# A change to a kernel

A Trainium2 kernel in raw Bass. Each change is traced through the code before it is run; then its result is given, and at the end why.

## The inputs

From the reference program:

~~~python
D_MODEL = 2048
BATCH = 1
SEQ = 256
DEPTH = 1
DEC_BATCH = 8
DEC_SEQ = 1
PAST_LEN = 2048
PAGE_SIZE = 128
EPS = 1e-6
MIX_WIDTH = D_MODEL
GLA_WIDTH = MIX_WIDTH // 2
GDN_WIDTH = MIX_WIDTH - GLA_WIDTH
GLA_HEADS = 4
GLA_DV = GLA_WIDTH // GLA_HEADS
GLA_DK = GLA_DV // 2
GLA_KW = GLA_HEADS * GLA_DK
GLA_GATE_RANK = 16
GLA_GATE_TEMP = 16.0
GDN_HEADS = 8
GDN_DV = GDN_WIDTH // GDN_HEADS
GDN_DK = GDN_DV
GDN_KW = GDN_HEADS * GDN_DK
GDN_VW = GDN_HEADS * GDN_DV
GDN_CONV_DIM = 2 * GDN_KW + GDN_VW
CONV_W = 4
CHUNK = 64
N_MEM = 256
XA_HEADS = 4
XA_HD = D_MODEL // XA_HEADS
D_FF = ((8 * D_MODEL + 767) // 768) * 256
IN_SIZES = (GLA_KW, GLA_KW, GLA_WIDTH, GLA_WIDTH, GLA_GATE_RANK, GDN_CONV_DIM, GDN_VW, GDN_HEADS, GDN_HEADS)
IN_COLS = sum(IN_SIZES)
kernel_name = "hybrid_gla_gdn_memory_decoder"
~~~

The reference program's inputs, by name, type and shape:

~~~text
x_prompt: float32 [1, 256, 2048]
x_sample: float32 [8, 1, 2048]
mem_prompt: float32 [1, 256, 2048]
cache_mem_k: float32 [1, 8, 256, 4, 512]
cache_mem_v: float32 [1, 8, 256, 4, 512]
state_gla: float32 [1, 8, 4, 128, 256]
state_gdn: float32 [1, 8, 8, 128, 128]
state_conv: float32 [1, 8, 3, 3072]
g_mix: float32 [1, 2048]
w_in: float32 [1, 2048, 7200]
gla_w_gate2: float32 [1, 16, 512]
gla_b_gate: float32 [1, 512]
gla_g_out: float32 [1, 256]
gdn_conv_w: float32 [1, 4, 3072]
gdn_a_log: float32 [1, 8]
gdn_dt_bias: float32 [1, 8]
gdn_g_out: float32 [1, 128]
w_out: float32 [1, 2048, 2048]
g_xattn: float32 [1, 2048]
g_mem: float32 [1, 2048]
xa_w_q: float32 [1, 2048, 2048]
xa_w_k: float32 [1, 2048, 2048]
xa_w_v: float32 [1, 2048, 2048]
xa_w_o: float32 [1, 2048, 2048]
g_ffn: float32 [1, 2048]
ffn_w_gate: float32 [1, 2048, 5632]
ffn_w_up: float32 [1, 2048, 5632]
ffn_w_down: float32 [1, 5632, 2048]
g_final: float32 [2048]
~~~

## The kernel

This version passes the check below. Parts that the changes do not touch are left out, as marked.

~~~python
from contextlib import ExitStack
import concourse.bass as bass
from concourse import mybir
F32 = mybir.dt.float32
R32 = mybir.dt.float32r
U32 = mybir.dt.uint32
ACT = mybir.ActivationFunctionType
ALU = mybir.AluOpType
AX_X = mybir.AxisListType.X
ds = bass.ds
P = 128
D = 2048
KT = D // P
T = 256
NB = 8
TT = T + NB
NC = T // P
EPS = 1e-6
GH, GDK, GDV = 4, 128, 256
HB = 8
RANK = 16
CT = 3 * HB
# ... lines 23 to 30 left out
XH, XD = 4, 512
# ... lines 32 to 36 left out
LEVELS = 8
SQUARE_LEVELS = 5
# ... lines 39 to 47 left out
        self.name, self.slots, self.k, self.s0, self.u0, self.t0 = name, slots, k, s0, u0, t0
# ... lines 49 to 66 left out
def build(nc, a, o):
    PH = plan()
    LAST = PH["dn1"]
    with ExitStack() as ctx:
        def sem(name):
            return ctx.enter_context(nc.semaphore(name))
        base = (nc.sbuf_base + 31) // 32 * 32
        class Here:
            at = base
        def place(name, shape, dt, at=None):
            n = 4
            for d in shape[1:]:
                n *= d
            if at is None:
                at = Here.at
                Here.at += (n + 31) // 32 * 32
            return nc.alloc_sbuf_tensor_at(name, shape, dt, offset=at)
# ... lines 84 to 86 left out
        ident = place("ident", [P, P], F32)
        ones = place("ones", [P, P], F32)
        tri = place("tri", [P, P], F32)
        LEVELS0 = Here.at
        levels = place("levels", [P, LEVELS, P], F32)
        consts = place("consts", [P, 2], F32)
# ... lines 93 to 102 left out
        C0 = Here.at
# ... lines 104 to 109 left out
        cv = place("cv", [P, CT, TT], F32)
# ... lines 111 to 118 left out
        B0 = Here.at
# ... lines 120 to 124 left out
        UNIT = 16 * P * 4
# ... lines 126 to 135 left out
        gs1 = place("gs1", [P, GH, GDV], F32, B0 + 8192)
        gsf = place("gsf", [P, GH, GDV], F32, B0 + 12288)
        gz = place("gz", [P, GH, TT], F32, B0)
        gaz = place("gaz", [P, GH, TT], F32, B0 + 4224)
        w2 = place("w2", [RANK, GH * GDK], F32, G0)
        tails = place("tails", [4 * CT, 3, P], F32, B0 + 10496)
        gvt = place("gvt", [P, NC, GH * GDV], F32, B0)
        gvrow = place("gvrow", [NB, GH * GDV], F32, A1 + 12288)
        ges = place("ges", [P, GH, NB], F32, CONVW0)
        gqe = place("gqe", [P, GH * NB, GH * NB], F32, C0)
        grow = place("grow", [GH * NB, GDV], F32, C0 + 4096)
        gkq = place("gkq", [P, GH, NB], F32, G0 + 256)
        gks = place("gks", [P, GH, NB], F32, CONVW0 + 128)
        gel = place("gel", [P, GH, 1], F32, G0 + 512)
        got = place("got", [P, 8, NB], F32, G0 + 544)
# ... lines 151 to 157 stand in the diff
        vb = place("vb", [P, 16, P], F32, C0 + 7 * UNIT)
        rlen = place("rlen", [P, 16, TT], F32, B0 - 8 * TT)
        bst = place("bst", [P, NB, HB, P], F32, RAW0)
        EG = place("EG", [P, HB, P], F32, B0)
        kbg = place("kbg", [P, HB, P], F32, B0 + 4096)
        nw = place("nw", [P, HB, P], F32, B0 + 8192)
        bs1 = place("bs1", [P, HB, P], F32, B0 + 12288)
        uu = place("uu", [P, 16, P], F32, S0)
        bsf = place("bsf", [P, HB, P], F32, B0)
        urow = place("urow", [HB * NB, P], F32, B0 + 4096)
        sbc = place("sbc", [P, 320], F32, B0 + 4096)
        sdiag = place("sdiag", [NB, 2, NB, HB], F32, C0 + 8 * UNIT)
        skq = place("skq", [P, NB, HB], F32, C0 + 8 * UNIT + 512)
        su = place("su", [P, NB, HB], F32, C0 + 8 * UNIT)
        gdk0 = place("gdk0", [P, 2, NB * HB], F32, C0 + 8 * UNIT + 256)
        gdk = place("gdk", [P, 2, NB * HB], F32, M0 + 83456 + 64)
        so = place("so", [P, NB, HB], F32, B0 + 5632)
        skq2 = place("skq2", [P, NB, HB], F32, B0 + 5888)
        srow = place("srow", [32, 4 * P], F32, B0 + 6144)
        sqk = cv[:, 16:24, 0:T]
        nsq = gla[:, 8:16, :]
        osq = cv[:, 8:16, :]
        ow_hi = place("ow_hi", [P, KT, TT], R32, M0)
        ow_lo = place("ow_lo", [P, KT, TT], R32, M0 + 4 * KT * TT)
        Q0 = M0 + 8 * KT * TT
# ... lines 183 to 213 left out
        ps = ctx.enter_context(nc.psum_tensor("ps", [P, 8, 512], F32))
        W4 = 4
        raw_landed = [sem(f"raw_landed{b}") for b in range(2)]
# ... lines 217 to 279 left out
        def act_link(act, ins):
            Count.act += 1
            ins.then_inc(act_order, 1)
            act.wait_ge(act_order, Count.act)
        def pool_link(pool, ins):
            Count.pool += 1
            ins.then_inc(pool_order, 1)
            pool.wait_ge(pool_order, Count.pool)
# ... lines 288 to 301 left out
        def load(sp, ph, i, j):
# ... lines 303 to 324 left out
            for dst, src in parts:
                sp.dma_start(dst, src).then_inc(raw_landed[r], 16)
# ... lines 327 to 329 left out
        def split_hi(act, ph, i, u):
            r, landed, half, b, n = unit_of(ph, i, u)
            act.wait_ge(raw_landed[r], landed)
# ... lines 333 to 386 left out
        N = {}
# ... lines 388 to 397 left out
        def W(eng, name, n):
            eng.wait_ge(N[name], n)
# ... lines 400 to 403 left out
        def dve_take(dve):
            R = rstd[:, :]
            def residual(ph, i, u, base, gain):
# ... lines 407 to 409 left out
                dve.wait_ge(x_ready, n + base + KT + 1)
                if gain is not None:
                    g = cols[:, ds(n + gain, 1)]
                    dve.tensor_scalar(act_hi[:, ds(n, 1), :], x[:, ds(n, 1), :], g, None, ALU.mult).then_inc(x_split, 1)
                    dve.wait_ge(x_split, n + base + 1)
# ... lines 415 to 423 left out
            def gdn(ph, i, u):
# ... lines 425 to 430 left out
                for j in range(CW):
                    w = convw[:, ds(n + j * CT, 1)]
                    for dst, src in ((cacc[:, b, 0:T], pre[:, b, j:j + T]),
# ... lines 434 to 437 left out
                        else:
                            ins = dve.scalar_tensor_tensor(out=dst, in0=src, scalar=w, in1=dst, op0=ALU.mult,
# ... lines 440 to 442 left out
            def gate_up(half):
                def f(ph, i, u):
# ... lines 445 to 458 left out
                    dve.tensor_tensor(ff_lo[:, ds(n, 1), :], f_s[:, b, :], ff_hi[:, ds(n, 1), :], ALU.subtract)\
                       .then_inc(ff_split, 1)
                return f
            def down(last):
                def f(ph, i, u):
                    if u < 2:
                        return
                    n = i * 2 + (u - 2)
                    tile_wait(dve, ph, i, u)
                    ins = dve.tensor_tensor(x[:, ds(n, 1), :], x[:, ds(n, 1), :], out_of(ph, u), ALU.add)
                    ins.then_inc(acc_free, 1)
# ... lines 470 to 476 stand in the diff
            return ps[:, b0 + n // 4, (n % 4) * P:(n % 4) * P + P]
        def heads_of(bank):
            return ps[:, bank, :].rearrange("p (u t) -> p u t", u=4)
        def halves(v, m):
# ... lines 481 to 483 left out
        def _(sp):
# ... lines 485 to 508 left out
            sp.wait_ge(units_done, PH["w_out"].u0 + UNIT_CREDIT)
# ... lines 510 to 517 left out
            sp.wait_ge(lo_split, PH["w_out"].u0 + LO_CREDIT)
# ... lines 519 to 544 left out
            def piece_in(p):
# ... lines 546 to 556 left out
                if p < NB * XH:
                    part = a["cache_mem_k"][0][n % NB, :, n // NB, :]
                else:
                    part = a["cache_mem_v"][0][n // XH, :, n % XH, :]
                sp.dma_start(dst[:, :, :], part.rearrange("(m p) d -> p m d", p=P)).then_inc(landed, 16)
# ... lines 562 to 599 left out
        def _(pool):
            pool_link(pool, pool.memset(levels[:, :, :], 0.0))
            pool_link(pool, pool.memset(consts[:, 0:1], EPS))
            pool_link(pool, pool.memset(consts[:, 1:2], 1.0))
            pool_link(pool, pool.memset(ones[:, :], 1.0))
            pool_link(pool, pool.affine_select(out=levels[:, 0, :], in_=levels[:, 0, :], compare_op=ALU.not_equal,
                                               fill=1.0, base=0, pattern=[[-1, P]], channel_multiplier=1))
            pool_link(pool, pool.tensor_copy(ident[:, :], levels[:, 0, :]))
            pool_link(pool, pool.affine_select(out=tri[:, :], in_=ones[:, :], compare_op=ALU.is_ge, fill=0.0, base=0,
                                               pattern=[[1, P]], channel_multiplier=-1))
            for l in range(1, LEVELS):
                m = 1 << (l - 1)
                v = levels[:, l, :].rearrange("p (n s m) -> p n s m", s=2, m=m)[:, :, 1, :]
                nb = P // (2 * m)
                pool_link(pool, pool.memset(v, 1.0))
                pool_link(pool, pool.affine_select(out=v, in_=v, compare_op=ALU.is_ge, fill=0.0, base=0,
# ... lines 616 to 621 stand in the diff
                waits(0)
                if k > 1:
                    pool.wait_ge(sum_ready, k - 1)
                pool.memset(ssq[:, 0:width], 0.0).then_inc(ssq_zero, 1)
                pool.wait_ge(ssq_zero, k)
                with pool.Fori(0, KT // 2) as i:
                    for b in range(2):
# ... lines 629 to 632 left out
                        pool.wait_ge(sq_ready, n + base + 1)
# ... lines 634 to 638 left out
            pool.wait_ge(acc_free, PH["w_out"].t0 + ACC_CREDIT)
# ... lines 640 to 643 left out
            W(pool, "gla_dec", LEVELS + 1)
            pool.memset(gqe[:, :, :], 0.0).then_inc(columns_ready, 1)
            W(pool, "gdn_vb", 4)
            pool_link(pool, pool.memset(sqk, 0.0))
            for m in range(2):
                for s in range(2):
# ... lines 650 to 674 stand in the diff
            with pool.Fori(0, KT // 2) as i:
                for b in range(2):
                    n = i * 2 + b
                    W(pool, "m_turned", n + 1)
                    pool.tensor_copy(mt[b], mrows[:, :, ds(i * 2 * P + b * P, P)]).then_inc(mt_ready, 1)
            pool_link(pool, pool.memset(window, 0.0))
# ... lines 681 to 684 left out
        def _(pe):
            def turn(dst, src):
                return pe.transpose(dst, src, ident[0:src.shape[0], 0:src.shape[0]])
            def sum_squares(k, width):
                pe.wait_ge(ssq_ready, KT * k)
                pe.matmul(ps[:, 7, 0:width], ones[:, :], ssq[:, 0:width], start=True, stop=True).then_inc(sum_ready, 1)
# ... lines 691 to 720 left out
            pe.wait_ge(acc_free, PH["w_out"].t0 + ACC_CREDIT)
# ... lines 722 to 789 left out
            for g in range(4):
                if g >= 2:
                    W(pe, "gdn_ktok", g - 1)
# ... lines 793 to 797 left out
                    mm.then_inc(N["gla_turned"], 1)
                    pe.wait_ge(gla_done, 1)
                for t in range(2):
                    for n in range(4):
# ... lines 802 to 813 stand in the diff
                    mm = pe.matmul(ps[0:32, 1, at:at + P], sqk[:, b, 32 * h:32 * h + 32], bst[:, b, h, :],
# ... lines 815 to 827 stand in the diff
                    tok = slice(c * P, (c + 1) * P)
                    at_n = slice(n * P, (n + 1) * P)
                    pe.matmul(ps[:, b0, at_n], sm(G_)[:, h, c:c + 1].broadcast_to([P, P]), tri[:, :], start=True, stop=True)
                    pe.matmul(ps[:, b0 + 2, at_n], cv[:, 8 + h, tok], cv[:, 8 + h, tok], start=True, stop=True)
                    mm = pe.matmul(ps[:, b0 + 3, at_n], cv[:, 8 + h, tok], cv[:, h, tok], start=True, stop=True)
                mm.then_inc(N["gdn_pair"], 1)
                if g == 3:
                    pe.wait_ge(columns_ready, 2)
# ... lines 836 to 841 stand in the diff
            W(pe, "gdn_sx", 1)
            for m in range(2):
                pe.matmul(ps[:, 1, m * 64:(m + 1) * 64], ones[0:NB, :],
                          sdiag[:, m, :, :].rearrange("p b h -> p (b h)"), start=True, stop=True)
# ... lines 846 to 879 stand in the diff
                    h = 4 * g + n
                    pe.matmul(unit_ps(g, n), kbg[:, h, :], U[:, 2 * h + 1, :], start=True, stop=True)
                    mm = pe.matmul(unit_ps(2 + g, n), U[:, 2 * h, :], vb[:, 2 * h, :], start=True, stop=True)
                mm.then_inc(N["gdn_f1"], 1)
            for g in range(2):
                W(pe, "gdn_e1", g + 1)
                for n in range(4):
                    h = 4 * g + n
                    pe.matmul(unit_ps(4 + g, n), ktok[:, 2 * h, :], uu[:, 2 * h, :], start=True, stop=True)
                    mm = pe.matmul(unit_ps(6 + g, n), uu[:, 2 * h, :], QK[:, 2 * h, :], start=True, stop=True)
                mm.then_inc(N["gdn_f2"], 1)
            for g in range(2):
                W(pe, "gdn_e2", g + 1)
                for n in range(4):
                    h = 4 * g + n
                    pe.matmul(unit_ps(g, n), U[:, 2 * h + 1, :], vb[:, 2 * h + 1, :], start=True, stop=False)
                    mm = pe.matmul(unit_ps(g, n), nw[:, h, :], bs1[:, h, :], start=False, stop=True)
                mm.then_inc(N["gdn_f3"], 1)
            turn(ps[0:NB * HB, 2, 0:P], su[:, :, :].rearrange("p b h -> p (b h)")).then_inc(N["gdn_u"], 1)
            for g in range(2):
                W(pe, "gdn_e3", g + 1)
                for n in range(4):
                    h = 4 * g + n
                    pe.matmul(unit_ps(4 + g, n), bs1[:, h, :], cv[:, h, P:T], start=True, stop=False)
                    pe.matmul(unit_ps(4 + g, n), uu[:, 2 * h + 1, :], QK[:, 2 * h + 1, :], start=False, stop=True)
                    mm = pe.matmul(unit_ps(6 + g, n), ktok[:, 2 * h + 1, :], uu[:, 2 * h + 1, :], start=True, stop=True)
                mm.then_inc(N["gdn_f4"], 1)
            for g in range(2):
                W(pe, "norm_sq", g + 2)
                b0 = 4 * g
                for t in range(4):
                    pe.matmul(ps[:, b0 + t // 2, (t % 2) * T:(t % 2 + 1) * T], ones[:, :], osq[:, 4 * g + t, 0:T],
                              start=True, stop=True)
                mm = pe.matmul(ps[:, 2 + g, 0:32], ones[:, :], osq[:, 4 * g:4 * g + 4, T:TT],
                               start=True, stop=True)
                mm.then_inc(N["norm_sum"], 1)
# ... lines 916 to 1044 left out
        MX, SUM, REC, MSUM, MRSTD = range(5)
        SCALE = XD ** -0.5
        @block.scalar
        def _(act):
            def split(ph, i, u):
                split_hi(act, ph, i, u)
            def rms(k, width, n):
                act.wait_ge(sum_ready, k)
                act_link(act, act.activation(rstd[:, 0:width], ps[:, 7, 0:width], ACT.Ln, scale=1.0 / n,
                                             bias=consts[:, 0:1]))
                act.activation(rstd[:, 0:width], rstd[:, 0:width], ACT.Exp, scale=-0.5).then_inc(rstd_ready, 1)
            def none(ph, i, u):
                pass
            def gdn_take(ph, i, u):
# ... lines 1059 to 1061 left out
                act.activation(cv[:, ds(n, 1), :], cacc[:, u % 2, :], ACT.Silu).then_inc(conv_done, 1)
            def length_squares(i, u):
                W(act, "gdn_sum", i * 4 + u + 1)
                act.activation(sq[:, u % 2, :], cv[:, ds(i * 4 + u, 1), :], ACT.Square).then_inc(N["gdn_sq"], 1)
# ... lines 1066 to 1151 left out
            act.activation(rlen[:, :, :], rlen[:, :, :], ACT.Exp, scale=-0.5).then_inc(N["gdn_ln"], 1)
# ... lines 1153 to 1161 left out
            for g, rows in enumerate((3 * CT, 4 * CT, 4 * CT)):
                act.activation(tails[0:rows, g, :], ps[0:rows, 1, g * P:(g + 1) * P], ACT.Copy).then_inc(N["tails_copied"], 1)
            W(act, "gla_dec", 1)
            act_link(act, act.activation(gaz[:, :, :], gaz[:, :, :], ACT.Exp, scale=-1.0))
            act.activation(sm(SP_), sm(SP_), ACT.Ln, bias=c1).then_inc(N["scalars"], 1)
            act.activation(gaz[:, :, :], gaz[:, :, :], ACT.Ln, bias=c1).then_inc(N["gla_exp"], 1)
# ... lines 1168 to 1170 left out
            act.activation(sm(EGL), sm(GL), ACT.Exp).then_inc(N["gdn_scal"], 1)
            W(act, "gla_la", 1)
            act.activation(ges[:, :, :], gz[:, :, T:TT], ACT.Exp).then_inc(N["gla_bgate"], 1)
            for l in range(1, LEVELS):
                W(act, "gla_dec", l + 1)
                act.activation(gE[l % 2][:, :, :], gE[l % 2][:, :, :], ACT.Exp).then_inc(N["gla_exp"], 1)
# ... lines 1177 to 1186 left out
            act.activation(gel[:, :, :], gb[:, :, T - 1:T], ACT.Exp).then_inc(N["gla_exp"], 1)
            W(act, "gla_turned", 2)
            for m in range(2):
                act.activation(gkdt[:, 4 * m:4 * m + 4, :], heads_of(m), ACT.Copy).then_inc(N["gla_tok"], 1)
            for m in range(2):
                act.activation(gvrow[:, m * 512:(m + 1) * 512], ps[0:NB, 2 + m, :], ACT.Copy).then_inc(N["gla_tok"], 1)
            W(act, "gla_mm", 1)
            act.wait_ge(tails_out, 16 * (1 + NB))
            for m in range(2):
                ins = act.activation(gs1[:, 2 * m:2 * m + 2, :], ps[:, m, :].rearrange("p (h v) -> p h v", h=2), ACT.Copy)
            ins.then_inc(N["gla_s"], 1)
            W(act, "gla_smm", NB)
            act.activation(grow[:, :], ps[0:GH * NB, 5, 0:GDV], ACT.Copy).then_inc(rows_copied, 1)
            act.wait_ge(new_rows_kept, 16)
            act.wait_ge(gla_done, 1)
            act.activation(nsq, gla[:, 0:8, :], ACT.Square).then_inc(N["norm_sq"], 1)
# ... lines 1203 to 1220 stand in the diff
            act.activation(sbc[:, :], ps[:, 1, 0:320], ACT.Copy).then_inc(sx_copied, 1)
            for l in range(2, LEVELS):
# ... lines 1223 to 1228 stand in the diff
                act.activation(nw[:, 4 * g:4 * g + 4, :], heads_of(g), ACT.Copy, scale=-1.0)
                act.activation(uu[:, 8 * g:8 * g + 8:2, :], heads_of(2 + g), ACT.Copy).then_inc(N["gdn_e1"], 1)
            for g in range(2):
                W(act, "gdn_f2", g + 1)
                act.activation(bs1[:, 4 * g:4 * g + 4, :], heads_of(4 + g), ACT.Copy)
                act.activation(cv[:, 4 * g:4 * g + 4, 0:P], heads_of(6 + g), ACT.Copy).then_inc(N["gdn_e2"], 1)
            for g in range(2):
                W(act, "gdn_f3", g + 1)
# ... lines 1237 to 1248 stand in the diff
                    act.activation(osq[:, 4 * g + 2 * t:4 * g + 2 * t + 2, 0:T],
                                   ps[:, 4 * g + t, :].rearrange("p (h t) -> p h t", h=2), ACT.Ln,
                                   bias=consts[:, 0:1], scale=1.0 / P)
                act.activation(osq[:, 4 * g:4 * g + 4, T:TT], ps[:, 2 + g, 0:32].rearrange("p (h b) -> p h b", h=4),
                               ACT.Ln, bias=consts[:, 0:1], scale=1.0 / P).then_inc(N["norm_rb"], 1)
            W(act, "norm_rb", GH + 1 + 2)
            for g in range(2):
                act.activation(osq[:, 4 * g:4 * g + 4, :], osq[:, 4 * g:4 * g + 4, :], ACT.Exp, scale=-0.5)\
                   .then_inc(N["norm_rb"], 1)
            act.wait_ge(gla_gated, 4)
            for g in range(2):
                act.wait_ge(o_gated, g + 1)
                for c in (g, 2 + g):
                    act.activation(ow_hi[:, 4 * c:4 * c + 4, :], gla[:, 16 + 4 * c:20 + 4 * c, :], ACT.Copy).then_inc(o_hi, 1)
            run("w_out", none, "x_q")
# ... lines 1264 to 1270 left out
            def keep_rows(g, v):
# ... lines 1272 to 1275 left out
                for c in range(2):
                    act.activation(vm[:, c, g * XD:(g + 1) * XD], ps[:, (ph.t0 + 2 * g + c) % 4, :], ACT.Copy,
                                   scale=small[:, MRSTD, c:c + 1]).then_inc(acc_free, 1)
            def keep_columns(g):
# ... lines 1280 to 1282 left out
                for m in range(2):
                    act.activation(flat(kT[:, 4 * g + 2 * m:4 * g + 2 * m + 2, :]), ps[:, 4 + m, :], ACT.Copy).then_inc(k_kept, 1)
            def exponentials(h):
                W(act, "att_max", h + 1)
                for c in range(NC):
                    ins = act.activation(pr[:, h, c * NM:(c + 1) * NM], ps[:, 4, c * NM:(c + 1) * NM], ACT.Exp, scale=SCALE,
                                         bias=small[:, MX, 2 * h + c:2 * h + c + 1],
                                         accum_out=small[:, SUM, 2 * h + c:2 * h + c + 1])
                ins.then_inc(N["att_exp"], 1)
            def first_values(n):
                dst, landed, count = piece_at(NB * XH + n)
                act.wait_ge(landed, count)
                act.activation(dst[:, 0, :], dst[:, 0, :], ACT.Copy, scale=pT_s[:, 0, n:n + 1]).then_inc(v_first, 1)
            for n in range(3 * KT):
                split(*unit_at(n + 2))
                if n in (4, 10, 18, 26):
# ... lines 1299 to 1302 left out
                    act.activation(q_rows[0:2 * NB, h % 2, :], ps[0:2 * NB, 6, :], ACT.Copy).then_inc(q_kept, 1)
# ... lines 1304 to 1309 left out
                if n in (23, 27, 31, 35):
                    h = (n - 23) // 4
                    W(act, "att_pturned", h + 1)
                    act.activation(prT[:, h, 0:2 * T], ps[:, 5, :], ACT.Copy).then_inc(N["att_pT"], 1)
# ... lines 1314 to 1325 left out
            act.activation(orow[:, :], ps[0:NB * XH, 6, :], ACT.Copy).then_inc(rows_copied, 1)
# ... lines 1327 to 1340 left out
        def _(dve):
            scaled, gdn, residual, gate_up, down = dve_take(dve)
            def link(ins):
                dve_link(dve, ins)
            def split(ph, i, u):
                split_lo(dve, ph, i, u)
# ... lines 1347 to 1359 left out
            def halves_of(k, src, gain, hi, lo, done):
# ... lines 1361 to 1363 left out
                dve.scalar_tensor_tensor(out=lo[:, k, 0:w], in0=src, scalar=g, in1=hi[:, k, 0:w], op0=ALU.mult,
                                         op1=ALU.subtract).then_inc(done, 1)
# ... lines 1366 to 1409 left out
            def b3(v, n):
                return v.unsqueeze(1).broadcast_to([P, n, P])
# ... lines 1412 to 1432 left out
            dve.reciprocal(sm(BETA), sm(EB)).then_inc(N["gdn_g"], 1)
            W(dve, "gdn_gcol", 1)
            dve.tensor_copy(sm(GC)[:, :, 2], sm(G_)[:, :, 2])
            dve.tensor_copy(sm(GL)[:, :, 2], sm(G_)[:, :, 2])
            dve.tensor_copy(sm(GC)[:, :, 0:2], ps[:, 2, 0:16].rearrange("p (c h) -> p h c", c=2))
            link(dve.tensor_copy(sm(GL)[:, :, 0:2], ps[:, 2, 16:32].rearrange("p (c h) -> p h c", c=2)))
            dve.tensor_tensor(sm(GD), sm(GL), sm(GC), ALU.subtract).then_inc(N["gdn_scal"], 1)
            W(dve, "gla_exp", 1)
            link(dve.scalar_tensor_tensor(out=gz[:, :, :], in0=gz[:, :, :], scalar=0.0, in1=gaz[:, :, :], op0=ALU.min,
                                          op1=ALU.subtract))
            link(dve.tensor_scalar(gz[:, :, :], gz[:, :, :], 1.0 / 16.0, None, ALU.mult))
            link(dve.tensor_scalar(gla[:, 0:GH, :], gla[:, 0:GH, :], GDK ** -0.5, None, ALU.mult))
            for h in range(GH):
                for c in range(NC):
                    tok = slice(c * P, (c + 1) * P)
                    ins = dve.tensor_tensor_scan(gb[:, h, tok], ones[:, :], gz[:, h, tok], 0.0, ALU.mult, ALU.add)
            ins.then_inc(N["gla_la"], 1)
            W(dve, "gla_la", 1)
# ... lines 1451 to 1456 stand in the diff
                v = gb[:, :, :].rearrange("p h (n s m) -> p (h n) s m", s=2, m=m)
                e = gE[l % 2][:, :, :].rearrange("p h (n s m) -> p (h n) s m", s=2, m=m)
                if l >= 3:
                    W(dve, "gla_lvl", l - 2)
                mid = v[:, :, 0, m - 1:m].broadcast_to([P, GH * nb, m])
                dve.tensor_tensor(e[:, :, 1, :], v[:, :, 1, :], mid, ALU.subtract)
                dve.tensor_tensor(e[:, :, 0, :], mid, v[:, :, 0, :], ALU.subtract).then_inc(N["gla_dec"], 1)
            def pick(l):
                W(dve, "gla_scored", l + 1)
                if l:
                    W(dve, "gla_picked", l)
                for m in range(2):
# ... lines 1469 to 1475 stand in the diff
            differences(1)
            for l in range(1, LEVELS):
                if l + 1 < LEVELS:
                    differences(l + 1)
# ... lines 1480 to 1492 left out
            dve.tensor_tensor(gE[0][:, :, :].rearrange("p h (c s) -> p (h c) s", s=P),
                              gv[:, :, P - 1:P].broadcast_to([P, GH * NC, P]), gv, ALU.subtract).then_inc(N["gla_eexp"], 1)
# ... lines 1495 to 1513 left out
            for h in range(GH):
                ins = dve.scalar_tensor_tensor(out=gsf[:, h, :], in0=gs1[:, h, :], scalar=gel[:, h, :],
# ... lines 1516 to 1519 left out
            link(dve.tensor_tensor(got[:, :, :].rearrange("p (h e) b -> p h e b", e=2),
                                   gla[:, 8:16, T:TT].rearrange("p (h e) b -> p h e b", e=2),
                                   ps[:, 4, 0:32].rearrange("p (h b) -> p h b", h=GH).unsqueeze(2).broadcast_to([P, GH, 2, NB]),
# ... lines 1523 to 1529 left out
            for g in range(4):
                W(dve, "gdn_turned", g + 1)
                dve.tensor_copy(vb[:, 4 * g:4 * g + 4, :], heads_of(4 * (g % 2) + 1)).then_inc(N["gdn_vb"], 1)
            def decays(g):
                W(dve, "gdn_pair", g + 1)
                for n in range(4):
# ... lines 1536 to 1543 stand in the diff
                if g == 0:
# ... lines 1545 to 1563 stand in the diff
            def sample_sums():
                for m, k in ((0, EG1), (1, BETA)):
                    dve.tensor_tensor(sdiag[:, m, :, :], i8, sm(k)[0:NB, :, 2].unsqueeze(1).broadcast_to([NB, NB, HB]), ALU.mult)
                dve.tensor_tensor(skq[:, :, :], on_samples(cv[:, 0:8, T:TT]), on_samples(cv[:, 8:16, T:TT]), ALU.mult)\
                   .then_inc(N["gdn_sx"], 1)
            def sample_outputs():
                dve.wait_ge(sx_copied, 1)
                decay, beta, dots = sbc[:, 0:64], sbc[:, 64:128], sbc[:, 128:192]
                dve.tensor_copy(gdk0[:, 0, :], decay)
                dve.tensor_copy(gdk0[:, 1, :].rearrange("p (b h) -> p b h", h=HB), on_samples(cv[:, 8:16, T:TT]))
                prod = sbc[:, 192:320].rearrange("p (n s) -> p s n", s=2)
                rows = [v[:, :, :].rearrange("p b h -> p (b h)") for v in (su, so, skq2)]
                link(dve.tensor_tensor(rows[0], prod[:, 1, :], decay, ALU.mult))
                link(dve.tensor_tensor(su[:, :, :], on_samples(cv[:, 16:24, T:TT]), su[:, :, :], ALU.subtract))
                link(dve.tensor_tensor(rows[0], rows[0], beta, ALU.mult))
                link(dve.tensor_tensor(rows[1], prod[:, 0, :], decay, ALU.mult))
                link(dve.tensor_tensor(rows[2], rows[0], dots, ALU.mult))
                dve.tensor_tensor(on_samples(cv[:, 0:8, T:TT]), so[:, :, :], skq2[:, :, :], ALU.add).then_inc(N["gdn_sval"], 1)
            def gla_gate(p):
                for j in (2 * p, 2 * p + 1):
                    ins = dve.scalar_tensor_tensor(out=gla[:, j, :], in0=gla[:, j, :],
                                                   scalar=cols[:, GAIN_GLA + j % 2:GAIN_GLA + j % 2 + 1], in1=nsq[:, p, :],
                                                   op0=ALU.mult, op1=ALU.mult)
                link(ins)
                v = gla[:, 16 + 2 * p:18 + 2 * p, :]
                dve.tensor_tensor(v, v, gla[:, 2 * p:2 * p + 2, :], ALU.mult).then_inc(gla_gated, 1)
            def units(v, g):
# ... lines 1591 to 1616 stand in the diff
                gla_gate(p)
            for g in range(2):
                W(dve, "gdn_f4", g + 1)
                dve.tensor_copy(cv[:, 4 * g:4 * g + 4, P:T], heads_of(4 + g)).then_inc(N["gdn_e4"], 1)
                link(dve.tensor_tensor(bsf[:, 4 * g:4 * g + 4, :], bs1[:, 4 * g:4 * g + 4, :],
                                       sm(EGL)[:, 4 * g:4 * g + 4, 1:2].broadcast_to([P, 4, P]), ALU.mult))
                dve.tensor_tensor(bsf[:, 4 * g:4 * g + 4, :], bsf[:, 4 * g:4 * g + 4, :], heads_of(6 + g), ALU.add)\
                   .then_inc(N["gdn_e4"], 1)
            dve.tensor_copy(gdk[:, :, :], gdk0[:, :, :])
            split(PH["w_out"], 0, 0)
            for g in range(2):
                W(dve, "norm_rb", GH + 1 + 2 + g + 1)
                for j in range(4 * g, 4 * g + 4):
                    ins = dve.scalar_tensor_tensor(out=cv[:, j, :], in0=cv[:, j, :], scalar=cols[:, GAIN_GDN:GAIN_GDN + 1],
# ... lines 1631 to 1633 left out
                dve.tensor_tensor(v, v, cv[:, 4 * g:4 * g + 4, :], ALU.mult).then_inc(o_gated, 1)
            for n, c in enumerate((0, 2, 1, 3)):
                dve.wait_ge(o_hi, n + 1)
                dve.tensor_tensor(ow_lo[:, 4 * c:4 * c + 4, :], gla[:, 16 + 4 * c:20 + 4 * c, :], ow_hi[:, 4 * c:4 * c + 4, :],
                                  ALU.subtract).then_inc(N["o_ready"], 1)
# ... lines 1639 to 1643 left out
            def query_and_memory(ph, i, u):
# ... lines 1645 to 1650 left out
                dve.scalar_tensor_tensor(out=ow_lo[:, ds(n, 1), 0:NM], in0=src, scalar=g, in1=ow_hi[:, ds(n, 1), 0:NM],
                                         op0=ALU.mult, op1=ALU.subtract).then_inc(m_taken, 1)
                queries(ph, i, u)
            def halve_query(h):
# ... lines 1655 to 1657 left out
                dve.tensor_tensor(q_both[:, h, :, 1, :], of_samples, q_hi[:, h, :, 0, :], ALU.subtract).then_inc(q_halved, 1)
# ... lines 1659 to 1685 left out
            dve.tensor_tensor(pick_row[:, :], ident[:, 0:NB], ident[:, NB:2 * NB], ALU.add).then_inc(q_halved, 1)
# ... lines 1687 to 1713 left out
            for j in range(KT):
# ... lines 1715 to 1719 left out
                dve.tensor_tensor(ow_lo[:, j, 0:T], src, ow_hi[:, j, 0:T], ALU.subtract).then_inc(N["att_oe"], 1)
# ... lines 1721 to 1725 left out
            dve.tensor_tensor(by_head(ow_lo[:, :, T:TT]), src, by_head(ow_hi[:, :, T:TT]), ALU.subtract).then_inc(N["s_oe"], 1)
            def new_state(half, i):
# ... lines 1728 to 1730 left out
                for h in range(heads):
                    k = gks[:, h, ds(i, 1)] if half == 0 else gdk[:, 1, ds(i * HB + h, 1)]
                    v = piece[:, h * n:(h + 1) * n]
                    ins = dve.scalar_tensor_tensor(out=v, in0=piece_row[:, h * n:(h + 1) * n], scalar=k, in1=v,
# ... lines 1735 to 1756 left out
            for g in range(4):
                for t in range(4):
                    k = 4 * g + t
                    ins = dve.scalar_tensor_tensor(out=yT[:, k, :], in0=x[:, k, :],
# ... lines 1761 to 1773 left out
def kernel(**inputs):
# ... lines 1775 to 1779 left out
    arrays, ins, outs = {}, {}, {}
    for name in _INS:
        v = _np.ascontiguousarray(inputs[name])
        arrays[f"in_{name}_dram"] = v
        ins[name] = nc.dram_tensor(f"in_{name}_dram", v.shape, _mybir.dt.from_np(v.dtype), kind="ExternalInput").ap()
# ... lines 1785 to 1789 left out
~~~

## The check

Each version is built for the chip and then run in the instruction-level simulator with its race detector on. The run must end, and the outputs must be finite and agree with the reference within bounds. A version can fail by a data race, a semaphore race, a deadlock, NaN or inf, wrong values, a read of memory that it has not written, or a refusal by the build. The simulator fills memory that was never written with NaN and refuses most reads of bytes that still belong to an earlier tile.

## Change 1, to the kernel above

~~~diff
--- before.py
+++ after.py
@@ -151,7 +151,6 @@
         U = place("U", [P, 16, P], F32, C0)
         Tm = place("Tm", [P, 16, P], F32, C0 + UNIT)
         Y = place("Y", [P, 16, P], F32, C0 + 2 * UNIT)
-        Bt = place("Bt", [P, 16, P], F32, C0 + 3 * UNIT)
         Lt = place("Lt", [P, 16, P], F32, C0 + 4 * UNIT)
         QK = place("QK", [P, 16, P], F32, C0 + 5 * UNIT)
         ktok = place("ktok", [P, 16, P], F32, C0 + 6 * UNIT)
@@ -470,7 +469,7 @@
                 return f
             return scaled, gdn, residual, gate_up, down
         G2 = [a["gla_w_gate2"][0], a["gla_b_gate"][0]]
-        DA, DB, TMP, SP_, EB, EAL, G_, BETA, GC, GL, GD, EG1, KD, EGL, KDB = range(15)
+        DA, DB, TMP, SP_, EB, EAL, G_, BETA, GC, GL, GD, EG1, KD, EGL, KDB, NBETA = range(16)
         def sm(k):
             return small[:, k, :].rearrange("p (h c) -> p h c", c=3)
         def unit_ps(b0, n):
@@ -616,6 +615,15 @@
                                                    pattern=[[-2 * m, nb], [0, m]], channel_multiplier=1))
                 pool_link(pool, pool.affine_select(out=v, in_=v, compare_op=ALU.is_ge, fill=0.0, base=m - 1,
                                                    pattern=[[2 * m, nb], [0, m]], channel_multiplier=-1))
+            m = 1 << SQUARE_LEVELS
+            nb = P // (2 * m)
+            pool_link(pool, pool.memset(levels[:, 0, :], 0.0))
+            v = levels[:, 0, :].rearrange("p (n s m) -> p n s m", s=2, m=m)[:, :, 0, :]
+            pool_link(pool, pool.memset(v, 1.0))
+            pool_link(pool, pool.affine_select(out=v, in_=v, compare_op=ALU.is_ge, fill=0.0, base=-m,
+                                               pattern=[[-2 * m, nb], [0, m]], channel_multiplier=1))
+            pool_link(pool, pool.affine_select(out=v, in_=v, compare_op=ALU.is_ge, fill=0.0, base=2 * m - 1,
+                                               pattern=[[2 * m, nb], [0, m]], channel_multiplier=-1))
             pool.memset(pre[:, :, 0:CW - 1], 0.0).then_inc(consts_ready, 1)
             def squares(k, waits, src, width):
                 base = KT * (k - 1)
@@ -650,25 +658,11 @@
                     ins = pool.tensor_copy(sqk[:, m:NB:2, 16 * m + s:16 * m + s + 34 * HB - 33:34],
                                            cv[:, 8 * s:8 * s + 8, T + m:TT:2].rearrange("p h b -> p b h"))
             ins.then_inc(columns_ready, 1)
+            W(pool, "gdn_lt", 4)
             for g in range(4):
-                W(pool, "gdn_lt", g + 1)
-                pool.tensor_tensor(Bt[:, 4 * g:4 * g + 4, :], Lt[:, 4 * g:4 * g + 4, :],
-                                   levels[:, 1, :].unsqueeze(1).broadcast_to([P, 4, P]), ALU.mult)\
-                    .then_inc(N["gdn_bt"], 1)
-            for l in range(2, LEVELS):
-                if l == LEVELS - 1:
-                    for g in range(4):
-                        v = QK[:, 4 * g:4 * g + 4, :]
-                        pool.tensor_tensor(v, v, tri[:, :].unsqueeze(1).broadcast_to([P, 4, P]), ALU.mult)\
-                            .then_inc(N["gdn_qkm"], 1)
-                for g in range(4):
-                    if l == 2:
-                        W(pool, "inv_ready", g + 1)
-                    else:
-                        W(pool, "y_done", 4 * (l - 3) + g + 1)
-                    pool.tensor_tensor(Bt[:, 4 * g:4 * g + 4, :], Lt[:, 4 * g:4 * g + 4, :],
-                                       levels[:, l, :].unsqueeze(1).broadcast_to([P, 4, P]), ALU.mult)\
-                        .then_inc(N["gdn_bt"], 1)
+                v = QK[:, 4 * g:4 * g + 4, :]
+                pool.tensor_tensor(v, v, tri[:, :].unsqueeze(1).broadcast_to([P, 4, P]), ALU.mult)\
+                    .then_inc(N["gdn_qkm"], 1)
             squares(2, taken(PH["w_out"]), x, TT)
             pool.memset(q_rows[:, :, :].bitcast(F32), 0.0).then_inc(columns_ready, 1)
             pool.wait_ge(mrows_landed, 16)
@@ -802,12 +796,6 @@
                         h, c = 2 * g + n // 2, n % 2
                         mm = turn(ps[:, 4 * (g % 2) + t, n * P:(n + 1) * P], cv[:, 8 + 8 * t + h, c * P:(c + 1) * P])
                 mm.then_inc(N["gdn_turned"], 1)
-            W(pe, "norm_sq", 1)
-            for t in range(GH):
-                bank = (2, 3, 6, 7)[t]
-                pe.matmul(ps[:, bank, 0:TT], ones[:, :], nsq[:, 2 * t, :], start=True, stop=False)
-                pe.matmul(ps[:, bank, 0:TT], ones[:, :], nsq[:, 2 * t + 1, :], start=False, stop=True)\
-                  .then_inc(N["norm_sum"], 1)
             def on_state(b):
                 for h in range(HB):
                     at = b // 2 * P
@@ -815,13 +803,19 @@
                                    start=b % 2 == 0 and h == 0, stop=b % 2 == 1 and h == HB - 1)
                 if b == NB - 1:
                     mm.then_inc(srow_done, 1)
+            def norm_sum(t):
+                W(pe, "norm_sq", 1)
+                if t:
+                    W(pe, "norm_rb", t)
+                pe.matmul(ps[:, 5, 0:TT], ones[:, :], nsq[:, 2 * t, :], start=True, stop=False)
+                pe.matmul(ps[:, 5, 0:TT], ones[:, :], nsq[:, 2 * t + 1, :], start=False, stop=True)\
+                  .then_inc(N["norm_sum"], 1)
             for g in range(4):
                 if g >= 2:
                     W(pe, "gdn_lt", g - 1)
                 else:
                     W(pe, "gdn_ktok", g + 3)
                     W(pe, "gdn_vb", g + 3)
-                    W(pe, "norm_rb", 2 * g + 2)
                 b0 = 4 * (g % 2)
                 for n in range(4):
                     h, c = 2 * g + n // 2, n % 2
@@ -836,6 +830,8 @@
                     pe.wait_ge(N["bst_landed"], 16)
                     for b in range(NB):
                         on_state(b)
+                        if b % 2 == 1:
+                            norm_sum(b // 2)
             pe.wait_ge(rows_copied, 2)
             for g in range(4):
                 mm = turn(ps[:, 1, 192 + 32 * g:224 + 32 * g], srow[:, g * P:(g + 1) * P])
@@ -846,34 +842,35 @@
             pe.matmul(ps[:, 1, 2 * 64:3 * 64], ones[:, :], skq[:, :, :].rearrange("p b h -> p (b h)"), start=True, stop=True)\
               .then_inc(N["gdn_sbc"], 1)
             W(pe, "gdn_lt", 4)
+            W(pe, "norm_rb", GH)
             for l in range(2, LEVELS):
                 for g in range(4):
                     W(pe, "inv_ready", 4 * (l - 2) + g + 1)
-                    W(pe, "gdn_bt", 4 * (l - 1) + g + 1)
                     if l == 2 and g == 1:
                         pe.wait_ge(sx_copied, 1)
                     for n in range(4):
-                        mm = pe.matmul(ps[:, g, n * P:(n + 1) * P], Bt[:, 4 * g + n, :], Tm[:, 4 * g + n, :],
+                        mm = pe.matmul(ps[:, g, n * P:(n + 1) * P], Lt[:, 4 * g + n, :], Tm[:, 4 * g + n, :],
                                        start=True, stop=True)
                     mm.then_inc(N["y_done"], 1)
                 for g in range(4):
                     W(pe, "y_copied", 4 * (l - 2) + g + 1)
-                    if l <= SQUARE_LEVELS:
+                    if l != SQUARE_LEVELS + 1:
+                        if l == LEVELS - 1:
+                            W(pe, "inv_ready", 4 * (l - 1))
                         for n in range(4):
                             v = 4 * g + n
-                            mm = pe.matmul(ps[:, 4 + g, n * P:(n + 1) * P], U[:, v, :], Y[:, v, :], start=True, stop=True)
+                            mm = pe.matmul(ps[:, 4 + g, n * P:(n + 1) * P], Y[:, v, :], U[:, v, :], start=True, stop=True)
                     else:
                         if g >= 2:
                             W(pe, "inv_ready", 4 * (l - 1) + g - 1)
                         b0 = 4 + 2 * (g % 2)
                         for n in range(4):
                             v = 4 * g + n
-                            if l < LEVELS - 1:
-                                pe.matmul(ps[:, b0, n * P:(n + 1) * P], U[:, v, :], Y[:, v, :], start=True, stop=True)
+                            pe.matmul(ps[:, b0, n * P:(n + 1) * P], U[:, v, :], Y[:, v, :], start=True, stop=True)
                             mm = pe.matmul(ps[:, b0 + 1, n * P:(n + 1) * P], Y[:, v, :], U[:, v, :], start=True, stop=True)
                     mm.then_inc(N["tyuy_done"], 1)
             W(pe, "inv_ready", 4 * (LEVELS - 1))
-            W(pe, "gdn_kbg", 1)
+            W(pe, "gdn_kbg", 3)
             W(pe, "gdn_qkm", 4)
             for g in range(2):
                 for n in range(4):
@@ -1203,18 +1200,15 @@
             for g in range(4):
                 W(act, "gdn_turned", g + 1)
                 act.activation(ktok[:, 4 * g:4 * g + 4, :], heads_of(4 * (g % 2)), ACT.Copy).then_inc(N["gdn_ktok"], 1)
-            for t in range(GH):
-                W(act, "norm_sum", t + 1)
-                act.activation(nsq[:, t, :], ps[:, (2, 3, 6, 7)[t], 0:TT], ACT.Ln, bias=consts[:, 0:1], scale=1.0 / GDV)\
-                   .then_inc(N["norm_rb"], 1)
             for g in range(4):
                 W(act, "gdn_dmin", g + 1)
                 W(act, "gdn_pair", g + 1)
                 act.activation(EG[:, 2 * g:2 * g + 2, :],
                                ps[:, 4 * (g % 2), :].rearrange("p (h c t) -> p h c t", h=2, c=2)[:, :, 1, :], ACT.Exp)
                 act.activation(QK[:, 4 * g:4 * g + 4, :], QK[:, 4 * g:4 * g + 4, :], ACT.Exp).then_inc(N["gdn_dexp"], 1)
-            W(act, "norm_rb", GH)
-            act.activation(nsq[:, 0:GH, :], nsq[:, 0:GH, :], ACT.Exp, scale=-0.5).then_inc(N["norm_rb"], 1)
+            for t in range(GH):
+                W(act, "norm_sum", t + 1)
+                act.activation(nsq[:, t, :], ps[:, 5, 0:TT], ACT.Copy).then_inc(N["norm_rb"], 1)
             act.wait_ge(srow_done, 1)
             act.activation(srow[:, :], ps[0:32, 1, :], ACT.Copy).then_inc(rows_copied, 1)
             W(act, "gdn_sbc", 1)
@@ -1223,6 +1217,9 @@
                 for g in range(4):
                     W(act, "y_done", 4 * (l - 2) + g + 1)
                     act.activation(Y[:, 4 * g:4 * g + 4, :], heads_of(g), ACT.Copy).then_inc(N["y_copied"], 1)
+            W(act, "norm_rb", GH)
+            act_link(act, act.activation(nsq[:, 0:GH, :], nsq[:, 0:GH, :], ACT.Ln, bias=consts[:, 0:1], scale=1.0 / GDV))
+            act.activation(nsq[:, 0:GH, :], nsq[:, 0:GH, :], ACT.Exp, scale=-0.5).then_inc(N["norm_rb"], 1)
             act.wait_ge(N["state_out"], 16)
             for g in range(2):
                 W(act, "gdn_f1", g + 1)
@@ -1237,12 +1234,12 @@
                 act.activation(uu[:, 8 * g + 1:8 * g + 8:2, :], heads_of(g), ACT.Copy).then_inc(N["gdn_e3"], 1)
             W(act, "gdn_u", 1)
             act.activation(urow[:, :], ps[0:NB * HB, 2, 0:P], ACT.Copy).then_inc(N["gdn_ub"], 1)
+            split(PH["w_out"], 0, 0)
+            W(act, "gdn_sval", 1)
             for g in range(2):
                 W(act, "gdn_e4", 2 * g + 1)
                 act.activation(osq[:, 4 * g:4 * g + 4, :], cv[:, 4 * g:4 * g + 4, :], ACT.Square).then_inc(N["norm_sq"], 1)
-            act.wait_ge(raw_landed[PH["w_out"].s0 % 2], 32 * (PH["w_out"].s0 // 2 + 1))
-            for u in range(2):
-                split(PH["w_out"], 0, u)
+            split(PH["w_out"], 0, 1)
             for g in range(2):
                 W(act, "norm_sum", GH + g + 1)
                 for t in range(2):
@@ -1451,6 +1448,7 @@
             W(dve, "prep", 1)
             W(dve, "gdn_scal", 2)
             dve.tensor_tensor(sm(KDB), sm(KD), sm(BETA), ALU.mult)
+            dve.tensor_scalar(sm(NBETA), sm(BETA), -1.0, None, ALU.mult)
             def differences(l):
                 m = 1 << (l - 1)
                 nb = T // (2 * m)
@@ -1469,7 +1467,7 @@
                     v = gsc[:, 4 * m:4 * m + 4, :]
                     mask = b3(levels[:, l, :], 4)
                     if l == 0:
-                        ins = dve.tensor_tensor(v, heads_of(m), mask, ALU.mult)
+                        ins = dve.tensor_tensor(v, heads_of(m), b3(ident[:, :], 4), ALU.mult)
                     else:
                         ins = dve.copy_predicated(v, mask.bitcast(U32), heads_of(2 * (l % 2) + m))
                 ins.then_inc(N["gla_picked"], 1)
@@ -1536,8 +1534,10 @@
                     ins = dve.tensor_scalar(QK[:, 4 * g + n, :], ps[:, 4 * (g % 2), n * P:(n + 1) * P],
                                             sm(GC)[:, 2 * g + n // 2, n % 2:n % 2 + 1], 0.0, ALU.subtract, ALU.min)
                 ins.then_inc(N["gdn_dmin"], 1)
+            decays(0)
             for g in range(4):
-                decays(g)
+                if g < 3:
+                    decays(g + 1)
                 W(dve, "gdn_dexp", g + 1)
                 b0 = 4 * (g % 2)
                 lt, qk = Lt[:, 4 * g:4 * g + 4, :], QK[:, 4 * g:4 * g + 4, :]
@@ -1545,19 +1545,28 @@
                     W(dve, "gla_smm", NB)
                 for n in range(4):
                     beta = sm(BETA)[:, 2 * g + n // 2, n % 2:n % 2 + 1]
+                    less = sm(NBETA)[:, 2 * g + n // 2, n % 2:n % 2 + 1]
                     at_n = slice(n * P, (n + 1) * P)
-                    dve.scalar_tensor_tensor(out=lt[:, n, :], in0=ps[:, b0 + 2, at_n], scalar=beta, in1=qk[:, n, :],
+                    dve.scalar_tensor_tensor(out=lt[:, n, :], in0=ps[:, b0 + 2, at_n], scalar=less, in1=qk[:, n, :],
                                              op0=ALU.mult, op1=ALU.mult)
                     ins = dve.scalar_tensor_tensor(out=qk[:, n, :], in0=ps[:, b0 + 3, at_n], scalar=beta, in1=qk[:, n, :],
                                                    op0=ALU.mult, op1=ALU.mult)
                 ins.then_inc(N["gdn_lt"], 1)
-            def scale_keys():
-                dve.tensor_tensor(cv[:, 0:HB, P:T], cv[:, 0:HB, P:T], EG[:, :, :], ALU.mult)
-                W(dve, "gdn_ktok", 4)
+            def scale_keys(part):
                 kt4 = four(ktok[:, :, :])
-                link(dve.tensor_tensor(kbg[:, :, :], kt4[:, :, 1, :], sm(EG1)[:, :, 1:2].broadcast_to([P, HB, P]), ALU.mult))
-                dve.tensor_tensor(kt4, kt4, sm(KDB)[:, :, 0:2].unsqueeze(3).broadcast_to([P, HB, 2, P]), ALU.mult)\
-                   .then_inc(N["gdn_kbg"], 1)
+                if part == 0:
+                    dve.tensor_tensor(cv[:, 0:HB, P:T], cv[:, 0:HB, P:T], EG[:, :, :], ALU.mult)
+                if part == 1:
+                    W(dve, "gdn_ktok", 4)
+                    dve.tensor_tensor(kbg[:, :, :], kt4[:, :, 1, :], sm(EG1)[:, :, 1:2].broadcast_to([P, HB, P]), ALU.mult)\
+                       .then_inc(N["gdn_kbg"], 1)
+                if part >= 2:
+                    if part == 2:
+                        W(dve, "gdn_kbg", 1)
+                    h0 = 4 * (part - 2)
+                    dve.tensor_tensor(kt4[:, h0:h0 + 4], kt4[:, h0:h0 + 4],
+                                      sm(KDB)[:, h0:h0 + 4, 0:2].unsqueeze(3).broadcast_to([P, 4, 2, P]), ALU.mult)\
+                       .then_inc(N["gdn_kbg"], 1)
             i8 = ident[0:NB, 0:NB].unsqueeze(2).broadcast_to([NB, NB, HB])
             def on_samples(v):
                 return v.rearrange("p h b -> p b h")
@@ -1591,26 +1600,28 @@
                 return v[:, 4 * g:4 * g + 4, :].rearrange("p n t -> p (n t)")
             sample_sums()
             for g in range(4):
-                W(dve, "gdn_bt", g + 1)
-                link(dve.tensor_tensor(U[:, 4 * g:4 * g + 4, :], b3(ident[:, :], 4), Bt[:, 4 * g:4 * g + 4, :], ALU.subtract))
+                ug, lt = U[:, 4 * g:4 * g + 4, :], Lt[:, 4 * g:4 * g + 4, :]
+                link(dve.tensor_copy(ug, b3(ident[:, :], 4)))
+                link(dve.copy_predicated(ug, b3(levels[:, 1, :], 4).bitcast(U32), lt))
                 dve.transpose(units(Tm, g), units(U, g)).then_inc(N["inv_ready"], 1)
             for l in range(2, LEVELS):
                 for g in range(4):
                     W(dve, "tyuy_done", 4 * (l - 2) + g + 1)
                     W(dve, "inv_ready", 4 * (l - 2) + g + 1)
                     tm, um = Tm[:, 4 * g:4 * g + 4, :], U[:, 4 * g:4 * g + 4, :]
+                    mask = b3(levels[:, l, :], 4).bitcast(U32)
                     if l <= SQUARE_LEVELS:
-                        link(dve.tensor_tensor(tm, tm, heads_of(4 + g), ALU.subtract))
-                        dve.transpose(units(U, g), units(Tm, g)).then_inc(N["inv_ready"], 1)
+                        link(dve.copy_predicated(um, mask, heads_of(4 + g)))
+                        dve.transpose(units(Tm, g), units(U, g)).then_inc(N["inv_ready"], 1)
+                    elif l == SQUARE_LEVELS + 1:
+                        b0 = 4 + 2 * (g % 2)
+                        dve.copy_predicated(tm, b3(levels[:, 0, :], 4).bitcast(U32), heads_of(b0))
+                        dve.copy_predicated(um, mask, heads_of(b0 + 1)).then_inc(N["inv_ready"], 1)
                     else:
-                        b0 = 4 + 2 * (g % 2)
-                        if l < LEVELS - 1:
-                            dve.tensor_tensor(tm, tm, heads_of(b0), ALU.subtract)
-                        dve.tensor_tensor(um, um, heads_of(b0 + 1), ALU.subtract).then_inc(N["inv_ready"], 1)
-                if l == 3:
-                    sample_outputs()
-                if l == SQUARE_LEVELS:
-                    scale_keys()
+                        dve.copy_predicated(um, mask, heads_of(4 + g)).then_inc(N["inv_ready"], 1)
+                if l <= SQUARE_LEVELS:
+                    scale_keys(l - 2)
+            sample_outputs()
             W(dve, "norm_rb", GH + 1)
             W(dve, "silu_g", 16)
             for p in range(GH):
~~~

### Trace

1. The diff, in order.
- Tile `Bt` (C0+3·UNIT) is dropped. Row `NBETA` = 15 of `small` is added.
- Pool: `levels[:, 0]` is rebuilt as a lower-left mask. The `Bt` products and `gdn_bt` waits go. The `QK` masking waits for `gdn_lt` 4.
- PE: the norm sums move from banks 2, 3, 6, 7 to bank 5, interleaved with `on_state`. The level loop reads `Lt` directly. `tyuy` computes `Y^T U`. The `gdn_kbg` wait becomes 3.
- ACT: norm copies go through bank 5, Ln and Exp come after the levels, a `gdn_sval` wait is added and one `split` moves.
- DVE: `NBETA`, `ident` in `pick(0)`, `decays` one group ahead, negated `Lt`, `scale_keys` in four parts at l=2..5, `copy_predicated` updates, and `sample_outputs()` moved from l=3 to after the level loop.

2. Level algebra. With `lt` negated by `less`, `Y = Lt^T Tm` and `Y^T U = U Lt U`, since `Tm` is the transpose of `U`. `U` is block diagonal with blocks of m, so the upper-right block of each 2m is U11·Lt12·U22, already negative. The mask for level l has rows [2mn, 2mn+m) and columns in the `s=1` half, which is that block. At l=2 (m=2) and l=5 (m=16, block 32) the 32×32 block transpose of the Vector engine still gives the full transpose. At l=6, `tm` takes `U^T Y` under `levels[:, 0]`: m=32, nb=2, rows [64n+32, 64n+64), columns of the `s=0` half, which is lower-left. At l=7 only `U` is needed. The algebra closes.

3. `copy_predicated` operands. Mask and destination are in SBUF, data is one PSUM operand (or `lt` in SBUF at the start). That is at most one tensor input from PSUM, as the Trainium skill's PSUM page asks of the Vector engine. All start at partition 0. Masks are 1.0 or 0.0 bits viewed as U32.

4. Masks. `ident` is copied from `levels[:, 0]` by a linked Pool copy before the rebuild, every rebuild step is linked, and `consts_ready` follows. `pick(0)` now uses `ident`. Any other reader of `levels[:, 0]` lies in left-out lines.

5. Row 15 of `small`. Its placement is left out, so its extent cannot be judged. `NBETA` is written on the DVE before its first read, many operations and waits later.

6. Pair loop. `decays(0)` needs `gdn_pair` 1. The trip g=0 runs `decays(1)`, needing pair 2, whose PE waits are `gdn_ktok` 4 and `gdn_vb` 4. The trip g=1 runs `decays(2)`: PE needs `gdn_lt` 1, incremented in trip 0. The trip g=2 runs `decays(3)`: PE needs `gdn_lt` 2, incremented in trip 1. No cycle arises. Bank 0 is rewritten for g=2 after `gdn_lt` 1, which follows `gdn_dexp` 1 and so the EG read.

7. Bank 5. Pairs use 0, 2, 3 and 4, 6, 7. Bank 5 last held the turned V of g=3, read before `gdn_vb` 4, which PE waits on at pair g=1. `norm_sum(t)` waits `norm_rb` t, so one sum is in the bank at a time. ACT writes `nsq[:, t]` only after the rows 2t and 2t+1 were summed; t=3 writes row 3, summed at t=1. Then `W(pe, "norm_rb", GH)` guards the level loop. `norm_rb` reaches 4, then 5 with Exp, then 7 and 9, as the later waits expect.

8. Level counts. `inv_ready` is 4 after the start, 20 after l=5, 24 after l=6, 28 after l=7. At l=6, g=2 waits 21, the release of banks 4 and 5. At l=7 PE waits 24 before banks 4 to 7. `gdn_kbg` counts part 1, 2, 3 = 3, matching the new wait.

9. Does the new order of `scale_keys` and `sample_outputs` respect the overlaid tiles? The placements are
`kbg = place("kbg", [P, HB, P], F32, B0 + 4096)`, 4096 bytes, B0+4096..8192;
`sbc` [P, 320] at B0+4096, up to 5376;
`so` at B0+5632 and `skq2` at B0+5888, 256 bytes each;
`srow` at B0+6144.
So `sbc` lies over heads 0, 1 and half of head 2 of `kbg`, and `so` with `skq2` fill head 3 exactly.

10. Formerly `sample_outputs()` ran at l=3 and the keys were scaled at l=5, so the sums were consumed first. Now part 1 at l=3 writes `kbg`, and `sample_outputs()` runs after l=7. ACT's `sbc` copy is ordered before that write: PE waited `sx_copied` 1 at l=2, g=1, and the DVE waited on later `tyuy_done`. `decay`, `beta`, `dots` and `prod` are therefore read from `kbg` values. `su` and the sample columns of `cv` come out finite but wrong.

11. Does anything order the writes of `so` and `skq2` against PE's reads of `kbg`? PE's f1 waits are `inv_ready` 28, `gdn_kbg` 3 and `gdn_qkm` 4. The 28th `inv_ready` is the last `copy_predicated` of l=7, ahead of `sample_outputs()` in the DVE's stream. Pool's `gdn_qkm` follows only `gdn_lt` 4. So PE reads `kbg[:, 3, :]` at g=0, n=3 in `pe.matmul(unit_ps(g, n), kbg[:, h, :], U[:, 2 * h + 1, :], ...)` while the DVE writes
`link(dve.tensor_tensor(rows[1], prod[:, 0, :], decay, ALU.mult))`, which is `so`. In the other direction, `sample_outputs` waits only `sx_copied` 1 and its own links, none of them on `gdn_f1`. Neither access is ordered before the other: a write against a read of the same SBUF bytes.

12. Is `su` still covered? PE transposes `su` after `gdn_e2` and `gdn_f3` work, and the two `gdn_e2` waits come from ACT copies that depend on PE only. `gdn_sval` is waited on by ACT, after `gdn_ub`, not by PE before `turn(..., su)`. Formerly the DVE's later `inv_ready` covered it. Now `su` is read with no order against its last DVE write: a second race. ACT's `urow` copy over B0+4096 is likewise unordered against the DVE's reads of `sbc`.

13. The rest. ACT's added `gdn_sval` wait orders `osq` squares after the `cv` sample columns, and the DVE reaches it without needing ACT's later work, so no deadlock shows. `split(PH["w_out"], 0, 0)` carries its own `raw_landed` wait in `split_hi`; the buffers it writes are left out.

14. Weighing. The overwritten `sbc` gives wrong values on every schedule, but they show only when outputs are compared. The unordered `so`/`skq2` writes against the `kbg` reads, and the unordered `su` read, lack a happens-before edge on every schedule, and the race detector meets them during the run. The forecast is a data race first, on `kbg` or `su`, with wrong values behind it.

Verdict before the run: it fails with a data race (chance of passing: 3 in 100).

### Result

The version read memory that it had not written, or went out of bounds.

~~~text
RuntimeError: Attempt to read data for sbuf tensor sbc_125 (id: 82) accessed memory that's potentially conflicting with
  - kbg_119 (line 83, 
~~~

## Trying a fix

Steps 9 and 10 found this: the refused read of `sbc_125` conflicts with `kbg_119`, whose placement at B0+4096 also holds `sbc`. The message is cut after line 83, which belongs to `kbg_119`. Repair: `sample_outputs()` must end before part 1 writes `kbg`; this also restores the orders missing in steps 11 and 12 without new space.

~~~diff
--- before.py
+++ after.py
@@ -1558,4 +1558,5 @@
                     dve.tensor_tensor(cv[:, 0:HB, P:T], cv[:, 0:HB, P:T], EG[:, :, :], ALU.mult)
                 if part == 1:
+                    W(dve, "gdn_sval", 1)
                     W(dve, "gdn_ktok", 4)
                     dve.tensor_tensor(kbg[:, :, :], kt4[:, :, 1, :], sm(EG1)[:, :, 1:2].broadcast_to([P, HB, P]), ALU.mult)\
@@ -1620,7 +1621,8 @@
                     else:
                         dve.copy_predicated(um, mask, heads_of(4 + g)).then_inc(N["inv_ready"], 1)
+                if l == 3:
+                    sample_outputs()
                 if l <= SQUARE_LEVELS:
                     scale_keys(l - 2)
-            sample_outputs()
             W(dve, "norm_rb", GH + 1)
             W(dve, "silu_g", 16)
~~~

At l=3 the sums read `sbc`, `so` and `skq2` first, and the wait on `gdn_sval` 1 holds the `kbg` write until they finish. Later `inv_ready` counts then cover `su` for PE and `sbc` for the `urow` copy. `sx_copied` depends on nothing that the DVE does later, so no deadlock is expected. What remains is a fault in left-out lines, such as another reader of `levels[:, 0]`, row 15 of `small`, or the buffers of the moved `split`. Chance of passing: 85 in 100.

The patched version passed the check.

The run confirms the cure: `sbc`, `so` and `skq2` are spent before part 1 writes `kbg`, and no hidden fault appeared; the patched version was not run on a chip. PE and `urow` are again covered by later `inv_ready` counts. The patch gives up one part of the change, `sample_outputs()` after the level loop. Whether the added wait on `gdn_sval` is needed was not tested alone.

## Why change 1 failed

The deciding rule comes from the check's text: most reads under the earlier tile's name of bytes that now hold another tile are refused. Before the change, `sample_outputs()` ran at l=3 and `kbg` was written only at l=5, so the same placement did no harm.

On a chip, which was not tried, the fault would do harm: the `kbg` write and the sums both run on the VectorE, whose queue the Trainium skill's PSUM page calls strict FIFO, so `sample_outputs()` would take scaled keys for its sums.

The trace in hindsight. Steps 9 and 10 reached the cause with correct bytes. Step 10 then went wrong: "`su` and the sample columns of `cv` come out finite but wrong" assumed that the simulator returns whatever bytes are there, though the check's text refuses most reads of bytes held for another tile.

Step 14 repeated this, "they show only when outputs are compared", and put the races first. The printed order decides otherwise: inside `sample_outputs()` the first `sbc` read precedes the first writes of `su`, `so` and `skq2`. The run stops before the writes on which the races of steps 11 and 12 over `kbg` and `su` rest.

Those hazards follow from the printed waits but were not reported by a run. The patched version lacks them, because `sample_outputs()` again stands ahead of the later `inv_ready` increments that PE waits for.

To carry over. When a change moves a consumer later or a producer earlier, recheck every tile placed over the same bytes for a write between fill and last read. If the overwritten tile is read under its old name, forecast, for most reads, the checker's refusal ahead of wrong values and of races that come later in the same stream.
